# A change to a kernel

A Trainium2 kernel in raw Bass. Each change is traced through the code before it is run; then its result is given, and at the end why.

## The inputs

From the reference program:

~~~python
D_MODEL = 1024
BATCH = 1
SEQ = 512
DEPTH = 2
N_META = 16
POOL_WIDTH = D_MODEL // 2
POOL_WINDOWS = (2, 4, 8, 16)
POOL_GROUPS = len(POOL_WINDOWS)
POOL_GROUP_DIM = POOL_WIDTH // POOL_GROUPS
N_HEADS = 8
QK_NOPE_DIM = 64
QK_ROPE_DIM = 32
QK_HEAD_DIM = QK_NOPE_DIM + QK_ROPE_DIM
V_HEAD_DIM = 64
MLA_WIDTH = N_HEADS * V_HEAD_DIM
KV_LORA_RANK = 256
Q_LORA_RANK = 768
ROPE_THETA = 10000.0
NORM_EPS = 1e-6
Q_BLOCK = 128
MASK_VALUE = -1e30
IN_SPLITS = (POOL_WIDTH, POOL_WIDTH, Q_LORA_RANK, KV_LORA_RANK, QK_ROPE_DIM, MLA_WIDTH, D_MODEL, D_MODEL)
D_IN = sum(IN_SPLITS)
IN_SPLIT_POINTS = tuple(int(v) for v in np.cumsum(IN_SPLITS)[:-1])
DEPTH_2 = 1
N_ATTN_HEADS = 8
SUB_HEAD_DIM = 64
V_HEAD_DIM_2 = 2 * SUB_HEAD_DIM
ATTN_WIDTH = N_ATTN_HEADS * V_HEAD_DIM_2
LAMBDA_BASE = 0.8
LAMBDA_AMP = 0.6
LAMBDA_RATE = 0.3
LRU_WIDTH = 1024
LRU_BLOCKS = 8
LRU_BLOCK_DIM = LRU_WIDTH // LRU_BLOCKS
CONV_WIDTH = 4
CONV_PAD_LEFT = (CONV_WIDTH - 1) // 2
LRU_C = 8.0
def setup_inputs(seed=0):
    out = dict(first_inputs(seed))
    for name, value in second_inputs(seed + 1).items():
        if name != "x":
            out[name + "_2"] = value
    return out
def setup_inputs(seed=0):
    import zlib
    import numpy as np
    out = dict(_drawn_inputs(seed))
    spreads = {}
    factors = {'norm_gain': 3.384,
     'pool_scale': 7.432,
     'q_a_norm_gain': 8.0,
     'kv_a_norm_gain': 8.0,
     'q_norm_gain': 8.0,
     'k_norm_gain': 8.0,
     'b_gates_2': 47.126,
     'q_norm_gain_2': 24.272,
     'k_norm_gain_2': 12.934,
     'attn_subln_gain_2': 109.695,
     'lru_ba_2': 200.0,
     'lru_bi_2': 200.0,
     'norm2_gain_2': 9.779,
     'b_group_router_2': 34.634,
     'b_expert_router_2': 44.8,
     'norm1_gain_2': 3.254,
     'lambda_q1_2': 6.163,
     'lambda_k1_2': 5.797,
     'lambda_k2_2': 5.626,
     'conv_w_2': 27.728,
     'conv_b_2': 64.0,
     'lru_wa_2': 45.512,
     'lru_wi_2': 43.408,
     'lru_lambda_2': 41.824,
     'w_lru_o_2': 8.0}
    for name, (base, spread) in spreads.items():
        noise = np.random.default_rng([zlib.crc32(name.encode()), seed]).standard_normal(out[name].shape)
        drawn = base * np.exp(spread * noise) if base else spread * noise
        out[name] = __import__('jax').numpy.asarray(drawn.astype(out[name].dtype))
    for name, factor in factors.items():
        out[name] = (out[name] * factor).astype(out[name].dtype)
    return out
~~~

## The kernel

This version passes the check below. Parts that the changes do not touch are left out, as marked.

~~~python
import math
from contextlib import ExitStack
import numpy as np
import concourse.bass as bass
from concourse import mybir
from concourse.alu_op_type import AluOpType as ALU
F32 = mybir.dt.float32
I32 = mybir.dt.int32
F32R = mybir.dt.float32r
U32 = mybir.dt.uint32
ACT = mybir.ActivationFunctionType
AX = mybir.AxisListType
P = 128
D = 1024
DC = D // P
SEQ = 512
META = 16
T = META + SEQ
# ... lines 19 to 22 left out
NOPE, ROPE, VD = 64, 32, 64
QK = NOPE + ROPE
QR, KVR = 768, 256
QC, KC = QR // P, KVR // P
POOLW = 512
PG = POOLW // P
# ... lines 29 to 32 left out
PAD = 16
LV = 22
C_U, C_Z, C_Q, C_ROPE, C_ZM, C_GP, C_GM = 0, 512, 1024, 2048, 2080, 2592, 3616
R_L, R_A, R_B, R_R, R_S, R_X, R_M, R_W, R_P, R_Q, R_WT, R_END = (
    0, 80, 400, 720, 800, 824, 904, 968, 1032, 1112, 1176, 1184)
R_V = 1200
R_KEY, R_TOP, R_SLOT = R_A, R_A + 128, R_A + 132
R_SEL, R_TO = (R_B, R_B + 64), (R_B + 128, R_B + 192)
SLOTS = 3
SLOT_F = 4096
# ... lines 43 to 46 left out
K_TIE = K_BD + P
K_LT = K_TIE + 16
K_IOTA = K_LT + P
K_TOKEN = K_IOTA + P
K_FIRST = K_TOKEN + 4
K_ONES = K_FIRST + 16
OVER = 7
# ... lines 54 to 57 left out
S = SEQ
QT = S // P
# ... lines 60 to 65 left out
GROUPS, EPG = 4, 4
EXPERTS = GROUPS * EPG
# ... lines 68 to 111 left out
        self.layer, self.before = None, {}
    def mark(self, sem, label=None, by=1):
        if self.layer == 0:
            self.before.setdefault(sem.name, self.value.get(sem.name, 0))
        self.value[sem.name] = self.value.get(sem.name, 0) + by
        if label is not None:
            assert (sem.name, label, self.layer) not in self.marks, label
            self.marks[sem.name, label, self.layer] = (self.inside and self.inside[0], self.value[sem.name])
# ... lines 120 to 138 left out
    def at(self, sem, label, back=0):
        if self.known is None:
            return 1
        marks = self.known.marks
        if self.layer is not None and back and self.layer == 0:
            return self.known.before[sem.name]
        if self.layer is not None and (sem.name, label, self.layer) in marks:
            return marks[sem.name, label, self.layer - back][1]
        key = (sem.name, label, None)
        loop, v = marks[key if key in marks else (sem.name, label, LAYERS - 1)]
        return self._value(sem.name, loop, v, back)
    def slot(self, label):
        if self.known is None:
            return 0
        slots = self.known.slots
        return next(slots[label, x] for x in (self.layer, None, LAYERS - 1) if (label, x) in slots)
# ... lines 155 to 158 left out
def program(nc, a, out, known=None, debug=None):
    n = Counts(known)
    mark, at, now = n.mark, n.at, n.now
    with ExitStack() as ctx:
# ... lines 163 to 174 left out
        upad, upad_split = sb_split("upad", [P, PG, PAD + T])
        zp, zp_split = sb_split("zp", [P, PG, T])
        latent, latent_split = sb_split("latent", [P, QC + KC, T])
# ... lines 178 to 182 left out
        o, o_split = sb_split("o", [P, PG, T])
        trig, trig_split = sb_split("trig", [P, 2, T])
        const = sb("const", [P, K_TIE])
        ones = sb("ones", [P, P])
        vecs = sb("vecs", [P, LAYERS * LV])
        lv = sb("lv", [P, LV])
        small = sb("small", [P, 16])
# ... lines 190 to 197 left out
        logits = sb("logits", [P, QT, GROUPS + EXPERTS])
        rt = sb("rt", [P, 1, 8])
        rows_of = sb("rows_of", [P, EXPERTS + 1], U32)
# ... lines 201 to 204 left out
        def late(k, count):
            return rope_w[:, k - K_TIE:k - K_TIE + count]
# ... lines 207 to 210 left out
        flat = latent[:, :, :].rearrange("p c t -> p (c t)")
# ... lines 212 to 250 left out
        ident, mask = const[:, K_IDENT:K_IDENT + P], const[:, K_MASK:K_MASK + P]
        xr = hres[:, :, META:T]
        h2 = h[:, :, 0:S]
        inv2 = inv[:, META:T]
        mean_tok, eps_tok, scale_tok = (logits[:, 0, i * QT:(i + 1) * QT] for i in range(3))
        h2_low = [ring_split[:, LOW + c * T:LOW + c * T + S] for c in range(DC)]
        h2_up = [h_split[:, c, 0:S] for c in range(DC)]
        y_up = [latent_split[:, c, 0:S] for c in range(DC)]
        y_low = [zp_split[:, c, 0:S] if c < PG else o_split[:, c - PG, 0:S] for c in range(DC)]
# ... lines 260 to 266 stand in the diff
        v2 = workf[:, 0:QT * D].rearrange("p (j n) -> p j n", j=QT)
        merged = work[:, :, 0:S]
        lru_x = latent
        gelu = [zp[:, c, 0:S] if c < PG else o[:, c - PG, 0:S] for c in range(DC)]
# ... lines 271 to 280 left out
        PAIRS = 16
        x_tok = workf[:, 0:QT * D].rearrange("p (i d) -> p i d", i=QT)
# ... lines 283 to 290 stand in the diff
        kropef_split = krope_split[:, :, :].rearrange("p c t -> p (c t)")
        x_gath = [flat[:, i * D:(i + 1) * D] for i in range(2)]
        x_up = [flat_split[:, 2 * D:3 * D], vflat[:, 0:D]]
# ... lines 294 to 299 left out
        RAW, UPS, HALF_W = 5, 6, SLOT_F // 2
        raw = [ring[:, i * SLOT_F:(i + 1) * SLOT_F] for i in (2, 0, 1)] + [hres[:, :, :].rearrange("p c t -> p (c t)")[:, 0:SLOT_F],
                                                                              qkf[:, 0:SLOT_F]]
# ... lines 303 to 312 stand in the diff
        act_evacuated = sem("act_evacuated")
        dve_evacuated = sem("dve_evacuated")
        act_made = sem("act_made")
        dve_made = sem("dve_made")
        pool_made = sem("pool_made")
        dve_step = sem("dve_step")
# ... lines 319 to 334 left out
        y_zeroed = sem("y_zeroed")
        summed = sem("summed")
        raw_loaded = [sem(f"raw_loaded{i}") for i in range(RAW)]
        w_up_made = sem("w_up_made")
        w_low_made = sem("w_low_made")
        first_half = sem("first_half")
# ... lines 341 to 381 left out
        def rope_weight(of):
            return of[:, :].rearrange("p (k m) -> p k m", k=DC)
# ... lines 384 to 390 stand in the diff
        place2 = dict(zip(GRANULES2, PLACE2))
        def spent_by(name):
# ... lines 393 to 452 left out
        def weight_up(jobs_, i):
            _, name, _ = jobs_[i]
            places = places_up(jobs_)
# ... lines 456 to 482 left out
        granules = [("gate", 0), ("up", 0)]
# ... lines 484 to 487 left out
        def granule_done(i):
            kind, e = granules[i]
            return {"gate": "g", "up": "eu", "down": "y"}[kind], e
        def granule_half(i, half, of):
            k, m = (DC, HID) if granules[i][0] != "down" else (HID // P, D)
            x = up_half[(2 * i + half) % UPS] if of == "up" else \
                (raw_low if of == "low" else raw)[i % RAW][:, half * HALF_W:(half + 1) * HALF_W]
            return x.rearrange("p (k m) -> p k m", m=m)
# ... lines 496 to 501 left out
        def _(sp):
# ... lines 503 to 544 left out
            for i, name in enumerate(("lambda_q1_2", "lambda_k1_2", "lambda_q2_2", "lambda_k2_2")):
                sp.dma_start(lamt[:, i * SUB:(i + 1) * SUB], a[name].to_broadcast([P, SUB])).then_inc(rest_loaded, 16)
# ... lines 547 to 562 left out
            for n.layer in range(LAYERS):
                for i, (name, src) in enumerate(layer_granules(n.layer)):
                    if n.layer or i >= 4:
                        load_granule(i, name, src)
                    if n.layer == LAYERS - 1 and name == "gm2":
# ... lines 568 to 570 left out
                        for x, gains in enumerate(("q_norm_gain_2", "k_norm_gain_2")):
                            sp.dma_start(gain2[:, x, :], a[gains].to_broadcast([P, SUB])).then_inc(const_loaded, 16)
# ... lines 573 to 575 left out
            sp.dma_start(rope_w[:, 0:K_END - K_TIE], a["const"][:, K_TIE:K_END]).then_inc(late_loaded, 16)
# ... lines 577 to 609 left out
            for i, (kind, e) in enumerate(granules):
                slot = i % RAW
                if i == SLOTS:
                    for t in range(QT):
                        sp.wait_ge(act_evacuated, at(act_evacuated, ("h_tok", t)))
                        sp.dma_start(h_rows[t * P:(t + 1) * P, :], h_tok[:, t, :]).then_inc(h_stored, 16)
                if i >= RAW:
# ... lines 617 to 623 stand in the diff
                else:
                    sp.wait_ge(h_stored, 16 * QT)
                    sp.wait_ge(x_in[0], 16)
                sp.dma_start(raw[slot].rearrange("p (k m) -> p k m", k=DC if kind != "down" else HID // P),
                             a[f"w_expert_{kind}_2"][0, e].rearrange("(k p) n -> p k n", p=P))\
                    .then_inc(raw_loaded[slot], 16)
            sp.wait_ge(psum_filled, at(psum_filled, ("y", EXPERTS - 1)))
# ... lines 631 to 637 left out
            for i in range(QT):
                sp.wait_ge(combined, i + 1)
                sp.dma_start(out[0, i * P:(i + 1) * P, :], x_tok[:, i, :]).then_inc(stored, 16)
            sp.wait_ge(stored, 16 * QT)
            if debug is not None:
                sp.wait_ge(dve_evacuated, at(dve_evacuated, ("out2", DC - 1)))
# ... lines 644 to 646 left out
        def _(pe):
# ... lines 648 to 652 left out
            def accumulator(label, reader):
                slot = len(jobs) % ACCS
                if len(jobs) >= ACCS:
                    for x in jobs[-ACCS]:
                        released(*x)
                jobs.append([(label, reader, n.layer)])
                n.slots[label, n.layer] = slot
                return acc[:, slot, :, :]
            def done(ins, label):
                ins.then_inc(psum_filled, 1)
                mark(psum_filled, label)
            def keep_busy(dst, count, moved):
                for _ in range(count):
                    nc.tensor.matmul(dst, ones[:, :], moved, start=True, stop=True)
# ... lines 667 to 674 left out
            def product(label, reader, lhs, rhs, rows_=P, at_row=0, before=None):
                dst = accumulator(label, reader)
                for k, w in enumerate(lhs):
                    if before:
                        before(k)
                    for half in range(2):
                        ins = nc.tensor.matmul(dst[at_row:at_row + rows_, half, 0:HALF], w,
                                               rhs(k)[:, half * HALF:(half + 1) * HALF],
                                               start=(k == 0), stop=(k == len(lhs) - 1),
                                               skip_group_check=True)
                done(ins, label)
            def product_split(label, reader, up, low, before=None):
# ... lines 687 to 693 left out
                for k in range(last + 1):
                    if before:
                        before(k)
                    for half in range(2):
                        c = slice(half * HALF, (half + 1) * HALF)
                        for i, (w, x) in enumerate(((w1, up[k]), (w1, low[k]), (w0, up[k]))):
                            ins = nc.tensor.matmul(dst[0:rows_, half, 0:HALF], w[:, k, :], x[:, c],
                                                   start=(k == 0 and i == 0), stop=(k == last and i == 2),
                                                   skip_group_check=True)
                done(ins, label)
            def first_products():
                dst = [accumulator(("c", c), act_evacuated) for c in range(2)]
                for k in range(DC):
                    pe.wait_ge(dve_made, at(dve_made, ("hlow", k)))
                    for c in range(2):
# ... lines 709 to 711 left out
                        for half in range(2):
                            t = slice(half * HALF, (half + 1) * HALF)
                            for i, (w, x) in enumerate(((w1, h_up[k]), (w1, h_low[k]), (w0, h_up[k]))):
                                ins = nc.tensor.matmul(dst[c][:, half, 0:HALF], w[:, k, :], x[:, t],
                                                       start=(k == 0 and i == 0), stop=(k == DC - 1 and i == 2),
                                                       skip_group_check=True)
# ... lines 718 to 975 left out
            def lx_passes(step):
                for x in range(passes_to[step], passes_to[step + 1]):
# ... lines 978 to 986 left out
                    ins = nc.tensor.matmul(lx_at[-1], w[:, k, :], moved[k], start=x == 0, stop=x == LX_PASSES - 1,
                                           skip_group_check=True)
# ... lines 989 to 1031 left out
            def lru(u):
# ... lines 1033 to 1036 left out
                if d == 0:
                    pe.wait_ge(pool_made, at(pool_made, ("conv", c)))
# ... lines 1039 to 1062 left out
            def router_product(dst, k):
                pe.wait_ge(dve_made, at(dve_made, ("h3", k)))
                r = SPAN * (k % 4)
# ... lines 1066 to 1072 stand in the diff
                for c in range(DC):
                    ins = nc.tensor.transpose(dst[:, c * P:(c + 1) * P], xr[:, c, i * P:(i + 1) * P], ident)
                done(ins, ("x_tok", i))
            for m in range(DC):
                product3(("out2", m), dve_evacuated, m2_up, m2_low,
                         before=(lambda k: pe.wait_ge(dve_made, at(dve_made, ("m2low", k)))) if m == 0 else None)
                if m == DC - 3:
# ... lines 1080 to 1119 stand in the diff
            BANK = {"g": acc[:, 0, 0, :], "eu": acc[:, 0, 1, :], "ht": acc[:, 3, 0, :], "pick": acc[:, 3, 1, :]}
            TWO = {"xt": acc[:, 1, :, :], "y": acc[:, 2, :, :]}
            def turn_tokens(label, source):
# ... lines 1123 to 1132 left out
            def three(dst, up, low, w_up_, w_low_, start, stop):
                for i, (x, w) in enumerate(((up, w_up_), (low, w_up_), (up, w_low_))):
                    ins = nc.tensor.matmul(dst, x, w, start=start and i == 0, stop=stop and i == 2,
                                           skip_group_check=True)
                return ins
            def into_hidden(kind, e):
# ... lines 1139 to 1141 left out
                for half in range(2):
                    pe.wait_ge(w_low_made, 2 * i + half + 1)
# ... lines 1144 to 1147 left out
                    if half == 0:
                        ins.then_inc(first_half, 1)
# ... lines 1150 to 1154 left out
            def out_of_hidden(e):
                i = granule_no["down", e]
                hu, hl = (t.rearrange("p (k s) -> p k s", k=HID // P) for t in (ht_up, ht_low))
                for half in range(2):
                    pe.wait_ge(w_low_made, 2 * i + half + 1)
# ... lines 1160 to 1166 left out
                    if half == 0:
                        ins.then_inc(first_half, 1)
# ... lines 1169 to 1235 left out
                        ins = nc.tensor.matmul(BANK["pick"][:, 0:1], picks[0][:, i, :],
                                               late(K_TOKEN + i, 1), start=(i == 0), stop=(i == QT - 1))
# ... lines 1238 to 1250 left out
        def _(act):
# ... lines 1252 to 1263 left out
            nc.scalar.activation(cosT, krope[NOPE:QK, 1, :], ACT.Sin, scale=-1.0,
                                 bias=small[NOPE:QK, 0:1]).then_inc(act_made, 1)
# ... lines 1266 to 1529 left out
            def result2(label):
                act.wait_ge(psum_filled, at(psum_filled, label))
                return acc[:, n.slot((label)), 0, :]
            def evacuated(ins, label):
                ins.then_inc(act_evacuated, 1)
                mark(act_evacuated, label)
            def made(ins, label):
                ins.then_inc(act_made, 1)
                mark(act_made, label)
            def root2(label, dst, width):
                evacuated(nc.scalar.activation(dst, result2(label), ACT.Sqrt, scale=1.0 / width,
                                               bias=small[:, 1:2]), label)
# ... lines 1542 to 1595 left out
            for s in range(STEPS2):
                if s < len(items2):
# ... lines 1598 to 1602 left out
                    for c in range(2):
                        b = 2 * (s % 2) + c
                        ins = nc.scalar.activation(probs2[s % 3][c], acc[:, slot, c, :], ACT.Exp, scale=SCALE2,
                                                   bias=rt[:, 0, b:b + 1], accum_out=rt[:, 0, 4 + b:5 + b])
# ... lines 1607 to 1630 left out
            for c in range(DC + LAG):
# ... lines 1632 to 1634 left out
                if c >= LAG:
# ... lines 1636 to 1638 left out
                    elif i == 0:
                        act.wait_ge(pool_made, at(pool_made, ("conv", DC - 1)))
# ... lines 1641 to 1644 left out
            for c in range(DC):
                act.wait_ge(pool_made, at(pool_made, ("lgs", c)))
                made(nc.scalar.activation(gelu[c], gelu[c], ACT.Gelu_apprx_tanh), ("gelu", c))
            def lru_gates(u):
# ... lines 1649 to 1658 left out
                evacuated(nc.scalar.activation(tmp[1], acc[:, slot, 1, :], ACT.Tanh, scale=0.5,
                                               bias=half_bias[:, b:b + 1]), ("lru", u))
                act.wait_ge(dve_made, at(dve_made, ("lru_z", u)))
                if u >= 4:
                    act.wait_ge(dve_made, at(dve_made, ("lru_y", lru_units[u - 4][1])))
# ... lines 1664 to 1670 left out
            def lru_upper(c):
                act.wait_ge(dve_made, at(dve_made, ("lru_y", c)))
# ... lines 1673 to 1698 left out
            for x, m in gl_yl[1:]:
                if x == "gl":
                    gate2(("gl", m), DC + m, DC + m)
                    if m > 1:
                        weights2_upper(job_no2["gl", m] + 2)
# ... lines 1704 to 1727 stand in the diff
                                               ACT.Copy), label)
            def gated(tag):
                act.wait_ge(psum_filled, at(psum_filled, ("g", tag)))
                act.wait_ge(dve_evacuated, at(dve_evacuated, ("ht", tag), back=1))
                evacuated(nc.scalar.activation(hid, acc[:, 0, 0, :], ACT.Silu), ("g", tag))
            def results(over, row):
                act.wait_ge(psum_filled, at(psum_filled, ("y", over)))
                act.wait_ge(y_stored, at(y_stored, ("y", over), back=1))
                evacuated(nc.scalar.activation(y_out, acc[:, 2, :, :].rearrange("p a b -> p (a b)"), ACT.Copy),
                          ("y", over))
                act.wait_ge(act_evacuated, at(act_evacuated, ("y", over)))
# ... lines 1739 to 1761 stand in the diff
                    act.wait_ge(psum_filled, at(psum_filled, ("eu", e - 2)))
                evacuated(nc.scalar.activation(x_up[e % 2], acc[:, 1, :, :].rearrange("p a b -> p (a b)"), ACT.Copy),
# ... lines 1764 to 1774 left out
            def expert_out(e):
                act.wait_ge(psum_filled, at(psum_filled, ("y", e)))
                if e:
                    act.wait_ge(y_main, 16 * e)
                evacuated(nc.scalar.activation(y_out, acc[:, 2, :, :].rearrange("p a b -> p (a b)"), ACT.Copy),
# ... lines 1780 to 1790 stand in the diff
                j = 2 * granule_no["gate", e + 1]
                weights_up(j + 2)
                weights_up(j + 3)
# ... lines 1794 to 1808 left out
            act.wait_ge(y_main, 16 * EXPERTS)
# ... lines 1810 to 1821 left out
        def _(dve):
# ... lines 1823 to 1828 left out
            def chain(ins):
                ins.then_inc(dve_step, 1)
                mark(dve_step)
                dve.wait_ge(dve_step, now(dve_step))
            def made(ins, label):
                ins.then_inc(dve_made, 1)
                mark(dve_made, label)
            def evacuated(ins, label):
                ins.then_inc(dve_evacuated, 1)
                mark(dve_evacuated, label)
# ... lines 1839 to 1906 left out
                evacuated(nc.vector.tensor_copy(sin_tok[:, :, half_:], src[:, 1, :, half_:]), "trig")
# ... lines 1908 to 2168 left out
            def result2(label):
                dve.wait_ge(psum_filled, at(psum_filled, label))
                return acc[:, n.slot((label)), 0, :]
# ... lines 2172 to 2348 left out
            for x, m in gl_yl[1:]:
# ... lines 2350 to 2353 left out
                weighed(("yl", m), ("gl", m), m, gate[:, m % 2, 0:S])
                dve.wait_ge(dve_evacuated, at(dve_evacuated, ("yl", m)))
# ... lines 2356 to 2381 stand in the diff
            evacuated(nc.vector.tensor_reduce(logits[:, :, :], src, AX.X, ALU.add), "logits_tok")
            dve.wait_ge(dve_evacuated, at(dve_evacuated, "logits_tok"))
            chain(tt(logits[:, :, :], logits[:, :, :], spread(inv_tok, GROUPS + EXPERTS), ALU.mult))
# ... lines 2385 to 2397 left out
            chain(nc.vector.tensor_reduce(R[:, R_R:R_R + 80], R[:, R_A:R_A + 320].rearrange("p (m j) -> p m j", j=4),
                                          AX.X, ALU.add))
            chain(nc.vector.tensor_reduce(R[:, R_S:R_S + 20], four, AX.X, ALU.max))
            made(tt(r(R_X, 20, 4), four, spread(R[:, R_S:R_S + 20], 4), ALU.subtract), "shifted")
# ... lines 2402 to 2407 stand in the diff
            chain(nc.vector.reciprocal(R[:, R_S:R_S + 20], R[:, R_S:R_S + 20]))
# ... lines 2409 to 2440 stand in the diff
                    dve.wait_ge(psum_filled, at(psum_filled, ("eu", e - 2)))
                evacuated(tt(x_low[e % 2], acc[:, 1, :, :].rearrange("p a b -> p (a b)"), x_up[e % 2].bitcast(F32),
                             ALU.subtract), ("xt", e))
# ... lines 2444 to 2447 left out
            def hidden_low(e):
                dve.wait_ge(act_evacuated, at(act_evacuated, ("ht", e)))
# ... lines 2450 to 2460 stand in the diff
                j = 2 * granule_no["gate", e + 1]
                weights_low(j + 2)
                weights_low(j + 3)
# ... lines 2464 to 2475 left out
            places = r(R_Q, QT, 16)
# ... lines 2477 to 2528 left out
            with dve.If(tiles > 0):
                with dve.Fori(0, tiles) as k:
# ... lines 2531 to 2536 left out
                    dve.wait_ge(psum_filled, at(psum_filled, ("pick", "+")))
                    made(nc.vector.tensor_copy(rows_of[:, 0:1], acc[:, 3, 1, 0:1]), ("rows_of", "+"))
# ... lines 2539 to 2552 left out
        def _(pool):
            nc.gpsimd.memset(vrows2, 0.0).then_inc(pool_step, 1)
            mark(pool_step)
            nc.gpsimd.memset(vrows, 0.0).then_inc(pool_made, 1)
# ... lines 2557 to 2559 left out
            def chain(ins):
                ins.then_inc(pool_step, 1)
                mark(pool_step)
                pool.wait_ge(pool_step, now(pool_step))
# ... lines 2564 to 2579 left out
            def low_part(dst, src, up, of, label):
                pool.wait_ge(act_made, at(act_made, of))
                nc.gpsimd.tensor_tensor(dst, src, up.bitcast(F32), ALU.subtract).then_inc(pool_made, 1)
# ... lines 2583 to 2587 left out
            for n.layer in range(LAYERS):
                pool.wait_ge(square_sum, at(square_sum, "sum", back=1))
                for c in range(1, QC + KC):
# ... lines 2591 to 2602 left out
                    else:
                        ins.then_inc(pool_made, 1)
# ... lines 2605 to 2609 left out
                for g in range(PG):
# ... lines 2611 to 2629 left out
                    ins.then_inc(pool_made, 1)
                    mark(pool_made, ("window", g))
                for i in range(len(JOBS_B)):
                    weights_low_part(JOBS_B, i)
                    if i == 1 and n.layer == LAYERS - 1:
                        nc.gpsimd.memset(o[:, :, 0:META], 0.0).then_inc(pool_made, 1)
# ... lines 2636 to 2641 left out
            def weights2_lower(i):
                label, name, j = JOBS_2[i]
                pool.wait_ge(act_made, at(act_made, ("wup",) + label))
                nc.gpsimd.tensor_tensor(columns2(name, j, ring_split), columns2(name, j), weight2_up(i).bitcast(F32),
                                        ALU.subtract).then_inc(pool_made, 1)
                mark(pool_made, ("wlow",) + label)
            for c in range(DC):
# ... lines 2649 to 2652 left out
                else:
                    pool.wait_ge(pool_made, at(pool_made, ("conv", c - 1)))
# ... lines 2655 to 2664 left out
                nc.gpsimd.tensor_tensor(lru_x[:, c, 0:S], y, z, ALU.add).then_inc(pool_made, 1)
                mark(pool_made, ("conv", c))
            for c in range(DC):
                pool.wait_ge(act_evacuated, at(act_evacuated, ("lg", c)))
                nc.gpsimd.tensor_tensor(gelu[c], gelu[c], inv2, ALU.mult).then_inc(pool_made, 1)
                mark(pool_made, ("lgs", c))
            pool.wait_ge(dve_made, at(dve_made, ("lru_y", DC - 1)))
            chain(nc.gpsimd.memset(padf[:, 0:D], 0.0))
# ... lines 2673 to 2680 stand in the diff
                nc.gpsimd.indirect_dma_start(x_gath[e % 2], None, h_rows,
                                             bass.IndirectOffsetOnAxis(rows_of[:, e:e + 1], 0)).then_inc(x_in[e % 2], 16)
            pool.wait_ge(dve_made, at(dve_made, "over"))
            tiles = pool.value_load(over_i[0:1, 0:1], min_val=0, max_val=OVER)
            with pool.If(tiles > 0):
                with pool.Fori(0, tiles) as k:
                    n.enter("over", k, 1)
                    pool.wait_ge(dve_made, at(dve_made, ("rows_of", "+")))
                    pool.sem_inc(held, 1)
                    nc.gpsimd.indirect_dma_start(x_gath[0], None, h_rows,
                                                 bass.IndirectOffsetOnAxis(rows_of[:, 0:1], 0)).then_inc(x_gathered, 16)
# ... lines 2692 to 2725 left out
~~~

## The check

Each version is built for the chip and then run in the instruction-level simulator with its race detector on. The run must end, and the outputs must be finite and agree with the reference within bounds. A version can fail by a data race, a semaphore race, a deadlock, NaN or inf, wrong values, a read of memory that it has not written, or a refusal by the build. The simulator fills memory that was never written with NaN and refuses most reads of bytes that still belong to an earlier tile. The race detector takes semaphore waits and drains, with what follows from them, as order. Queue order serves between TensorE's matmuls and transposes, except in the row-tile case below; on another engine it does not order a compute instruction's write after an earlier compute instruction's read, whatever the distance. It also counts as data races, when nothing orders them, two engines on one PSUM bank and 32-partition quadrant, reads included; two matmuls from different row tiles of one tiling mode into one bank and quadrant; and two Pool instructions in which different Q7 cores both read or both write the same 16 partitions, the cores being counted from each operand's start partition. A wait on an engine's compute instruction covers its earlier compute instructions. Most reads of SBUF or PSUM bytes last written under another tensor's name are refused, padding included.

## Change 1, to the kernel above

~~~diff
--- before.py
+++ after.py
@@ -260,7 +260,7 @@
         m2_up = [qk_split[:, c, 0:S] for c in range(DC)]
         m2_low = [work_split[:, c, 0:S] for c in range(DC)]
         logits_row = v[:, 0, :]
-        squared_tok = [flat[:, i * D:(i + 1) * D] for i in range(QT)]
+        squared2 = [latent[:, c, 0:S] for c in range(DC)]
         inv_tok = rt[:, 0, 0:QT]
         q2, k2 = qk[:, 0:DC, 0:S], qk[:, DC:, 0:S]
         workf = work[:, :, :].rearrange("p c t -> p (c t)")
@@ -283,8 +283,9 @@
         h_tok = qkf[:, 0:QT * D].rearrange("p (i d) -> p i d", i=QT)
         returned = qkf[:, 0:8 * D].rearrange("p (i d) -> p i d", i=8)
         zpf = zp[:, :, :].rearrange("p c t -> p (c t)")
-        picks = [trig[:, :, :].rearrange("p c t -> p (c t)")[:, i * 512:(i + 1) * 512]
-                 .rearrange("p (i s) -> p i s", i=QT) for i in range(2)]
+        picks, picks_whole = ([x[:, :, :].rearrange("p c t -> p (c t)")[:, i * 512:(i + 1) * 512]
+                               .rearrange("p (i s) -> p i s", i=QT) for i in range(2)] for x in (trig, trig_split))
+        R_whole = o_split[:, :, :].rearrange("p c t -> p (c t)")
         vtok = v[:, :, :].rearrange("p c t -> p (c t)")
         flat_split = latent_split[:, :, :].rearrange("p c t -> p (c t)")
         kropef = krope[:, :, :].rearrange("p c t -> p (c t)")
@@ -303,10 +304,11 @@
         raw_low = [ring_split[:, i * SLOT_F:(i + 1) * SLOT_F] for i in (2, 0, 1)] \
             + [x[:, :, :].rearrange("p c t -> p (c t)")[:, 0:SLOT_F] for x in (hres_split, qk_split)]
         h_halves, qk_halves = (x[:, :, :].rearrange("p c t -> p (c t)") for x in (h_split, qk_split))
-        up_half = [h_halves[:, 0:HALF_W], h_halves[:, HALF_W:2 * HALF_W],
-                   qk_halves[:, DC * T:DC * T + HALF_W], qk_halves[:, DC * T + HALF_W:DC * T + 2 * HALF_W],
+        up_half = [qk_halves[:, DC * T:DC * T + HALF_W], qk_halves[:, DC * T + HALF_W:DC * T + 2 * HALF_W],
                    zp_split[:, :, :].rearrange("p c t -> p (c t)")[:, 0:HALF_W],
-                   upad_split[:, :, :].rearrange("p c t -> p (c t)")[:, 0:HALF_W]]
+                   upad_split[:, :, :].rearrange("p c t -> p (c t)")[:, 0:HALF_W],
+                   h_halves[:, 0:HALF_W], h_halves[:, HALF_W:2 * HALF_W]]
+        EARLY_SPLITS = 4
         R = o[:, :, :].rearrange("p c t -> p (c t)")
         acc = ctx.enter_context(nc.psum_tensor("acc", [P, ACCS, 2, 512], F32))
         psum_filled = sem("psum_filled")
@@ -384,7 +386,7 @@
         GRANULES2 = ([f"{x}{i}" for x in ("q", "k", "v", "lx", "lg") for i in range(4)]
                      + ["lru0", "ga0", "ao0", "ga1", "ao1", "ga2", "lru1", "ao2", "ga3", "ao3", "gl0", "lo0", "gl1",
                         "lo1", "gl2", "lo2", "gl3", "lo3", "xo0", "xo1", "xo2", "xo3"])
-        PLACE2 = [0, 1, 2, 3] * 5 + [0, 1, 2, 3, 1, 2, 0, 3, 1, 2, 3, 0, 1, 2, 3, 0, 1, 2, 3, 0, 1, 2]
+        PLACE2 = [0, 1, 2, 3] * 5 + [0, 1, 2, 3, 1, 2, 0, 3, 1, 2, 3, 0, 1, 2, 0, 3, 1, 2, 0, 1, 3, 2]
         WIDE = 2 * P
         COLS2 = {f"{x}{i}": 1024 * j + WIDE * i
                  for j, x in enumerate(("q", "k", "v", "lx", "lg", "ga", "gl")) for i in range(4)}
@@ -617,7 +619,7 @@
                     label = granule_done(i - RAW)
                     sp.wait_ge(psum_filled, at(psum_filled, label))
                 elif slot < SLOTS:
-                    sp.wait_ge(psum_filled, at(psum_filled, (("gl", DC - 1), ("out2", 5), ("out2", DC - 1))[slot]))
+                    sp.wait_ge(psum_filled, at(psum_filled, (("gl", DC - 1), ("out2", 3), ("out2", DC - 1))[slot]))
                 elif slot == SLOTS:
                     sp.wait_ge(psum_filled, at(psum_filled, ("x_tok", QT - 1)))
                     sp.wait_ge(dve_made, at(dve_made, ("h3", DC - 1)))
@@ -1066,7 +1068,7 @@
                 return nc.tensor.matmul(dst[r:r + GROUPS + EXPERTS, 0, :], router[:, k, :], h2[:, k, :], start=(k < 4),
                                         stop=(k >= 4), skip_group_check=True)
             def x_turn(i):
-                dst = accumulator(("x_tok", i), dve_evacuated if i < QT - 1 else act_evacuated)
+                dst = accumulator(("x_tok", i), act_evacuated)
                 dst = dst.rearrange("p a b -> p (a b)")
                 if i == 0:
                     pe.wait_ge(dve_evacuated, at(dve_evacuated, ("out2", DC - 1)))
@@ -1080,40 +1082,49 @@
                     to_logits = accumulator("logits", dve_evacuated)
                     for k in range(4):
                         router_product(to_logits, k)
-            x_turn(0)
             for k in range(4, DC):
                 ins = router_product(to_logits, k)
             done(ins, "logits")
-            x_turn(1)
+            def norm_sums():
+                dst = accumulator("ss_2", act_evacuated)
+                pe.wait_ge(pool_made, at(pool_made, "norm_sum"))
+                pe.wait_ge(act_made, at(act_made, ("sq2", DC - 1)))
+                for i in range(QT):
+                    for x in (squared2[0], squared2[DC - 1]):
+                        ins = nc.tensor.matmul(dst[:, 0, i:i + 1], x[:, i * P:(i + 1) * P], ones[:, 0:1],
+                                               start=x is squared2[0], stop=x is not squared2[0])
+                done(ins, "ss_2")
+            def h_turn(i):
+                dst = accumulator(("h_tok", i), act_evacuated).rearrange("p a b -> p (a b)")
+                for c in range(DC):
+                    ins = nc.tensor.transpose(dst[:, c * P:(c + 1) * P], h2[:, c, i * P:(i + 1) * P], ident)
+                done(ins, ("h_tok", i))
+            norm_sums()
+            h_turn(0)
             dst = accumulator("logits_tok", dve_evacuated)
             pe.wait_ge(dve_evacuated, at(dve_evacuated, "logits"))
             for i in range(QT):
                 ins = nc.tensor.transpose(dst[:, 0, i * P:(i + 1) * P], logits_row[:, i * P:(i + 1) * P], ident)
             done(ins, "logits_tok")
-            x_turn(2)
-            x_turn(3)
+            for i in range(1, QT):
+                h_turn(i)
             for i in range(QT):
-                dst = accumulator(("h_tok", i), act_evacuated).rearrange("p a b -> p (a b)")
-                for c in range(DC):
-                    ins = nc.tensor.transpose(dst[:, c * P:(c + 1) * P], h2[:, c, i * P:(i + 1) * P], ident)
-                done(ins, ("h_tok", i))
+                x_turn(i)
+            dst = accumulator("places", dve_evacuated)
+            keep_busy(dst[:, 1, 0:256], 2, const[:, 0:256])
             pe.wait_ge(dve_made, at(dve_made, "chosen"))
-            dst = accumulator("places", dve_evacuated)
-            chosen = R[:, R_M:R_M + 64]
-            for i in range(QT):
-                for j in range(i + 1):
-                    lhs = late(K_LT, P) if j == i else ones[:, :]
-                    nc.tensor.matmul(dst[:, 0, 16 * i:16 * i + 16], lhs, chosen[:, 16 * j:16 * j + 16],
-                                     start=(j == 0), stop=(j == i))
-            for j in range(QT):
-                ins = nc.tensor.matmul(dst[:, 0, 64:80], ones[:, :], chosen[:, 16 * j:16 * j + 16],
-                                       start=(j == 0), stop=(j == QT - 1))
+            chosen = R[:, R_M:R_M + 80]
+            for shift in range(QT + 1):
+                ins = nc.tensor.matmul(dst[:, 0, 16 * shift:80], ones[:, :] if shift else late(K_LT, P),
+                                       chosen[:, 0:80 - 16 * shift], start=(shift == 0), stop=(shift == QT),
+                                       skip_group_check=True)
             done(ins, "places")
             dst = accumulator("rows_of", dve_evacuated)
             for j in range(2):
                 pe.wait_ge(dve_made, at(dve_made, ("pick", j)))
                 for i in range(QT):
-                    ins = nc.tensor.matmul(dst[:, 0, 0:EXPERTS], picks[j][:, i, :], R[:, R_TO[j] + 16 * i:R_TO[j] + 16 * i + 16],
+                    ins = nc.tensor.matmul(dst[:, 0, 0:EXPERTS], picks_whole[j][:, i, :],
+                                           R_whole[:, R_TO[j] + 16 * i:R_TO[j] + 16 * i + 16],
                                            start=(j == 0 and i == 0), stop=(j == 1 and i == QT - 1))
             done(ins, "rows_of")
             drained()
@@ -1704,24 +1715,49 @@
                 else:
                     weights2_upper(job_no2["yl", m] + 2)
                     merged2_upper(m)
+            def weights_up(j):
+                if j >= 2 * len(granules):
+                    return
+                i, half = divmod(j, 2)
+                if half == 0:
+                    act.wait_ge(raw_loaded[i % RAW], 16 * (i // RAW + 1))
+                if j < 2:
+                    act.wait_ge(dve_made, at(dve_made, ("lru_y", DC - 1)))
+                elif j == 2:
+                    act.wait_ge(psum_filled, at(psum_filled, ("yl", DC - 1)))
+                elif j == 3:
+                    act.wait_ge(y_zeroed, 16 * OVER)
+                elif j < UPS:
+                    act.wait_ge(psum_filled, at(psum_filled, "logits"))
+                    act.wait_ge(psum_filled, at(psum_filled, ("h_tok", QT - 1)))
+                elif j >= UPS and half:
+                    act.wait_ge(psum_filled, at(psum_filled, granule_done((j - UPS) // 2)))
+                elif j >= UPS:
+                    act.wait_ge(first_half, (j - UPS) // 2 + 1)
+                nc.scalar.activation(granule_half(i, half, "up"), granule_half(i, half, "raw"), ACT.Copy)\
+                    .then_inc(w_up_made, 1)
             for m in range(DC):
                 weights2_upper(job_no2["out2", m] + 2)
-            nc.scalar.activation(small[:, 14:15], small[:, 1:2], ACT.Sqrt)
+                if m >= 3 and m - 3 < EARLY_SPLITS:
+                    weights_up(m - 3)
+                act.wait_ge(dve_evacuated, at(dve_evacuated, ("out2", m)))
+                made(nc.scalar.activation(squared2[m], xr[:, m, :], ACT.Square), ("sq2", m))
+                if m == DC - 2:
+                    nc.scalar.activation(small[:, 14:15], small[:, 1:2], ACT.Sqrt)
             def both(label):
                 act.wait_ge(psum_filled, at(psum_filled, label))
                 return acc[:, n.slot((label)), :, :].rearrange("p a b -> p (a b)")
+            act.wait_ge(psum_filled, at(psum_filled, "ss_2"))
+            evacuated(nc.scalar.activation(inv_tok, acc[:, n.slot(("ss_2")), 0, 0:QT], ACT.Sqrt, scale=1.0 / D,
+                                           bias=small[:, 1:2]), "ss_2")
+            act.wait_ge(dve_made, at(dve_made, "inv_tok"))
             for i in range(QT):
-                made(nc.scalar.activation(squared_tok[i], both(("x_tok", i)), ACT.Square, accum_out=inv_tok[:, i:i + 1]), ("sq2", i))
-            act.wait_ge(act_made, at(act_made, ("sq2", QT - 1)))
-            made(nc.scalar.activation(inv_tok, inv_tok, ACT.Sqrt, scale=1.0 / D, bias=small[:, 1:2]), "ss_2")
-            evacuated(nc.scalar.activation(x_tok[:, QT - 1, :], both(("x_tok", QT - 1)), ACT.Copy), ("x_tok", QT - 1))
+                evacuated(nc.scalar.activation(h_tok[:, i, :], both(("h_tok", i)), ACT.Copy, scale=inv_tok[:, i:i + 1]),
+                          ("h_tok", i))
+            for i in range(QT):
+                evacuated(nc.scalar.activation(x_tok[:, i, :], both(("x_tok", i)), ACT.Copy), ("x_tok", i))
             act.wait_ge(dve_made, at(dve_made, "shifted"))
             made(nc.scalar.activation(R[:, R_X:R_X + 80], R[:, R_X:R_X + 80], ACT.Exp), "shares")
-            for i in range(QT):
-                if i == 0:
-                    act.wait_ge(dve_made, at(dve_made, "inv_tok"))
-                evacuated(nc.scalar.activation(h_tok[:, i, :], both(("h_tok", i)), ACT.Copy, scale=inv_tok[:, i:i + 1]),
-                          ("h_tok", i))
             def turned(label):
                 act.wait_ge(psum_filled, at(psum_filled, label))
                 evacuated(nc.scalar.activation(x_exp, acc[:, 1, :, :].rearrange("p a (k s) -> p (a k) s", s=P),
@@ -1739,23 +1775,6 @@
                 act.sem_inc(held, 1)
                 act.dma_start(y_rows[bass.ds(row, P), :], y_out).then_inc(y_stored, 16)
                 mark(y_stored, ("y", over), 16)
-            def weights_up(j):
-                if j >= 2 * len(granules):
-                    return
-                i, half = divmod(j, 2)
-                if half == 0:
-                    act.wait_ge(raw_loaded[i % RAW], 16 * (i // RAW + 1))
-                if j < 2:
-                    act.wait_ge(psum_filled, at(psum_filled, "logits"))
-                    act.wait_ge(psum_filled, at(psum_filled, ("h_tok", QT - 1)))
-                elif j == 5:
-                    act.wait_ge(y_zeroed, 16 * OVER)
-                elif j >= UPS and half:
-                    act.wait_ge(psum_filled, at(psum_filled, granule_done((j - UPS) // 2)))
-                elif j >= UPS:
-                    act.wait_ge(first_half, (j - UPS) // 2 + 1)
-                nc.scalar.activation(granule_half(i, half, "up"), granule_half(i, half, "raw"), ACT.Copy)\
-                    .then_inc(w_up_made, 1)
             def expert_turned(e):
                 act.wait_ge(psum_filled, at(psum_filled, ("xt", e)))
                 if e >= 2:
@@ -1780,11 +1799,9 @@
                           ("y", e))
                 act.wait_ge(act_evacuated, at(act_evacuated, ("y", e)))
                 act.dma_start(y_rows[e * P:(e + 1) * P, :], y_out).then_inc(y_main, 16)
-            for j in range(4):
+            for j in range(EARLY_SPLITS, UPS):
                 weights_up(j)
             expert_turned(0)
-            for j in range(4, 6):
-                weights_up(j)
             expert_turned(1)
             expert_gated(0)
             for e in range(EXPERTS - 1):
@@ -2356,26 +2373,29 @@
                 made(tt(merged[:, m, :], merged[:, m, :], gate[:, m % 2, 0:S], ALU.add), ("mg2", m))
                 weights2_lower(job_no2["yl", m] + 2)
                 merged2_lower(m)
+            def weights_low(j):
+                i, half = divmod(j, 2)
+                dve.wait_ge(w_up_made, j + 1)
+                nc.vector.tensor_tensor(granule_half(i, half, "low"), granule_half(i, half, "raw"),
+                                        granule_half(i, half, "up").bitcast(F32), ALU.subtract).then_inc(w_low_made, 1)
             for m in range(DC):
                 evacuated(stt(out=xr[:, m, :], in0=result2(("out2", m)), scalar=0.5, in1=xr[:, m, :],
                               op0=ALU.mult, op1=ALU.add), ("out2", m))
                 dve.wait_ge(dve_evacuated, at(dve_evacuated, ("out2", m)))
                 made(ts(h2[:, m, :], xr[:, m, :], vec2[:, V_N2 + m:V_N2 + m + 1], None, ALU.mult), ("h3", m))
                 weights2_lower(job_no2["out2", m] + 2)
+                if m >= 3 and m - 3 < EARLY_SPLITS:
+                    weights_low(m - 3)
+                if m == DC - 2:
+                    nc.vector.memset(R[:, R_M + 64:R_M + 80], 0.0)
+                    nc.vector.memset(rows_of[:, EXPERTS:], 0)
             def r(at_, *dims):
                 x = R[:, at_:at_ + math.prod(dims)]
                 return x if len(dims) == 1 else x.rearrange("p (a b) -> p a b", a=dims[0])
             def spread(x, count):
                 return x.unsqueeze(2).to_broadcast([P, x.shape[1], count])
             evacuated(nc.vector.tensor_copy(logits_row, result2("logits")), "logits")
-            def x_copy(i):
-                dve.wait_ge(act_made, at(act_made, ("sq2", i)))
-                slot = n.slot(("x_tok", i))
-                evacuated(nc.vector.tensor_copy(x_tok[:, i, :], acc[:, slot, :, :].rearrange("p a b -> p (a b)")),
-                          ("x_tok", i))
-            for i in range(QT - 1):
-                x_copy(i)
-            dve.wait_ge(act_made, at(act_made, "ss_2"))
+            dve.wait_ge(act_evacuated, at(act_evacuated, "ss_2"))
             made(nc.vector.reciprocal(inv_tok, inv_tok), "inv_tok")
             dve.wait_ge(dve_made, at(dve_made, "inv_tok"))
             src = result2("logits_tok").rearrange("p (i g n) -> p i n g", i=QT, g=4)[:, :, 0:GROUPS + EXPERTS, :]
@@ -2402,6 +2422,26 @@
             chain(ts(R[:, R_R:R_R + 16], R[:, R_R:R_R + 16], 0.5, None, ALU.is_lt))
             chain(ts(R[:, R_R + 16:R_R + 80], R[:, R_R + 16:R_R + 80], 1.5, None, ALU.is_lt))
             made(tt(r(R_M, 16, 4), r(R_R + 16, 16, 4), spread(R[:, R_R:R_R + 16], 4), ALU.mult), "chosen")
+            dve.wait_ge(dve_made, at(dve_made, "chosen"))
+            ids = late(K_FIRST, 16).unsqueeze(1).to_broadcast([P, QT, 16])
+            chain(tt(r(R_KEY, QT, 16), r(R_M, QT, 16), ids, ALU.mult))
+            chain(nc.vector.tensor_reduce(R[:, R_TOP:R_TOP + 4], r(R_KEY, QT, 16), AX.X, ALU.max))
+            chain(tt(r(R_SEL[0], QT, 16), r(R_KEY, QT, 16), spread(R[:, R_TOP:R_TOP + 4], 16), ALU.is_equal))
+            chain(tt(R[:, R_SEL[1]:R_SEL[1] + 64], R[:, R_M:R_M + 64], R[:, R_SEL[0]:R_SEL[0] + 64], ALU.subtract))
+            by_choice = [P, 2, QT, 16]
+            chain(tt(R_whole[:, R_TO[0]:R_TO[0] + 128].rearrange("p (j i e) -> p j i e", j=2, i=QT),
+                     R[:, R_SEL[0]:R_SEL[0] + 128].rearrange("p (j i e) -> p j i e", j=2, i=QT),
+                     late(K_TOKEN, 4).unsqueeze(1).unsqueeze(3).to_broadcast(by_choice), ALU.mult))
+            src = result2("places")
+            chain(tt(r(R_KEY, 2, 64), r(R_SEL[0], 2, 64), src[:, 0:64].unsqueeze(1).to_broadcast([P, 2, 64]), ALU.mult))
+            chain(nc.vector.tensor_reduce(R[:, R_SLOT:R_SLOT + 8], r(R_KEY, 8, 16), AX.X, ALU.add))
+            def pick(dst, place):
+                iota = late(K_IOTA, P).unsqueeze(1).to_broadcast([P, QT, P])
+                return tt(dst, iota, place.to_broadcast([P, QT, P]), ALU.is_equal)
+            for j in range(2):
+                made(pick(picks_whole[j], R[:, R_SLOT + 4 * j:R_SLOT + 4 * j + 4].unsqueeze(2)), ("pick", j))
+            evacuated(nc.vector.tensor_copy(R[:, R_P:R_P + 80], src[:, 0:80]), "places")
+            evacuated(nc.vector.tensor_copy(rows_of[:, 0:EXPERTS], result2("rows_of")[:, 0:EXPERTS]), "rows_of")
             dve.wait_ge(act_made, at(act_made, "shares"))
             chain(tt(R[:, R_X + 16:R_X + 80], R[:, R_X + 16:R_X + 80], R[:, R_R + 16:R_R + 80], ALU.mult))
             chain(nc.vector.tensor_reduce(R[:, R_S:R_S + 20], r(R_X, 20, 4), AX.X, ALU.add))
@@ -2409,32 +2449,8 @@
             chain(tt(r(R_S + 4, 4, 4), r(R_S + 4, 4, 4), spread(R[:, R_S:R_S + 4], 4), ALU.mult))
             chain(tt(r(R_W, 16, 4), r(R_X + 16, 16, 4), spread(R[:, R_S + 4:R_S + 20], 4), ALU.mult))
             chain(tt(R[:, R_W:R_W + 64], R[:, R_W:R_W + 64], R[:, R_M:R_M + 64], ALU.mult))
-            ids = late(K_FIRST, 16).unsqueeze(1).to_broadcast([P, QT, 16])
-            chain(tt(r(R_KEY, QT, 16), r(R_M, QT, 16), ids, ALU.mult))
-            chain(nc.vector.tensor_reduce(R[:, R_TOP:R_TOP + 4], r(R_KEY, QT, 16), AX.X, ALU.max))
-            chain(tt(r(R_SEL[0], QT, 16), r(R_KEY, QT, 16), spread(R[:, R_TOP:R_TOP + 4], 16), ALU.is_equal))
-            chain(tt(R[:, R_SEL[1]:R_SEL[1] + 64], R[:, R_M:R_M + 64], R[:, R_SEL[0]:R_SEL[0] + 64], ALU.subtract))
-            tokens = spread(late(K_TOKEN, 4), 16)
-            for j in range(2):
-                chain(tt(r(R_TO[j], QT, 16), r(R_SEL[j], QT, 16), tokens, ALU.mult))
-            src = result2("places")
-            evacuated(nc.vector.tensor_copy(R[:, R_P:R_P + 80], src[:, 0:80]), "places")
-            dve.wait_ge(dve_evacuated, at(dve_evacuated, "places"))
-            def pick(dst, place):
-                iota = late(K_IOTA, P).unsqueeze(1).to_broadcast([P, QT, P])
-                return tt(dst, iota, place.to_broadcast([P, QT, P]), ALU.is_equal)
-            for j in range(2):
-                chain(tt(R[:, R_KEY:R_KEY + 64], R[:, R_SEL[j]:R_SEL[j] + 64], R[:, R_P:R_P + 64], ALU.mult))
-                chain(nc.vector.tensor_reduce(R[:, R_SLOT + 4 * j:R_SLOT + 4 * j + 4], r(R_KEY, QT, 16), AX.X, ALU.add))
-                made(pick(picks[j], R[:, R_SLOT + 4 * j:R_SLOT + 4 * j + 4].unsqueeze(2)), ("pick", j))
-            evacuated(nc.vector.tensor_copy(rows_of[:, 0:EXPERTS], result2("rows_of")[:, 0:EXPERTS]), "rows_of")
-            dve.wait_ge(dve_evacuated, at(dve_evacuated, "rows_of"))
-            made(nc.vector.memset(rows_of[:, EXPERTS:], 0), "rows_of")
-            def weights_low(j):
-                i, half = divmod(j, 2)
-                dve.wait_ge(w_up_made, j + 1)
-                nc.vector.tensor_tensor(granule_half(i, half, "low"), granule_half(i, half, "raw"),
-                                        granule_half(i, half, "up").bitcast(F32), ALU.subtract).then_inc(w_low_made, 1)
+            for j in range(EARLY_SPLITS, UPS):
+                weights_low(j)
             def expert_low(e):
                 dve.wait_ge(act_evacuated, at(act_evacuated, ("xt", e)))
                 if e >= 2:
@@ -2450,11 +2466,7 @@
                 if e:
                     dve.wait_ge(psum_filled, at(psum_filled, ("y", e - 1)))
                 evacuated(tt(ht_low, acc[:, 3, 0, :], ht_up.bitcast(F32), ALU.subtract), ("ht", e))
-            for j in range(4):
-                weights_low(j)
             expert_low(0)
-            for j in range(4, 6):
-                weights_low(j)
             expert_low(1)
             expert_hidden(0)
             for e in range(EXPERTS - 1):
@@ -2673,8 +2685,17 @@
             for k in range(OVER):
                 pool.dma_start(y_rows[(EXPERTS + k) * P:(EXPERTS + k + 1) * P, :], padf[:, 0:D])\
                     .then_inc(y_zeroed, 16)
+            for c in range(1, DC - 1):
+                if c == 1:
+                    pool.wait_ge(act_made, at(act_made, ("sq2", 0)))
+                pool.wait_ge(act_made, at(act_made, ("sq2", c)))
+                ins = nc.gpsimd.tensor_tensor(squared2[0], squared2[0], squared2[c], ALU.add)
+                if c < DC - 2:
+                    chain(ins)
+            ins.then_inc(pool_made, 1)
+            mark(pool_made, "norm_sum")
             pool.wait_ge(h_stored, 16 * QT)
-            pool.wait_ge(dve_made, at(dve_made, "rows_of"))
+            pool.wait_ge(dve_evacuated, at(dve_evacuated, "rows_of"))
             for e in range(EXPERTS):
                 if e >= 2:
                     pool.wait_ge(psum_filled, at(psum_filled, ("xt", e - 2)))
~~~

### Trace

**1. The hunks, in order.**
- `squared2` is eight chunks of `latent`, replacing four rows of `flat`.
- `picks_whole` and `R_whole` are the float32r forms of `trig` and `o`.
- `up_half` is reordered: two qk upper halves, zp, upad, then two h halves. `EARLY_SPLITS = 4`.
- `PLACE2` has a new tail, and SP's wait for raw slot 1 becomes ("out2", 3).
- PE: `x_turn` moves after `h_turn`. `norm_sums` is new. "places" takes 5 matmuls and "rows_of" reads the float32r forms.
- Act: four weight splits and the squares enter the out2 loop. Act copies every x_tok, and "ss_2" moves to act_evacuated.
- DVE: four low splits and one memset move early, one memset is new, selection comes before the shares, and `x_copy` goes.
- Pool: a chain adds the squares, and the rows_of wait changes semaphore.

**2. Ring places.** Does SP load raw[1] over weights still in use? A granule is 8 × 256 = 2048 floats and a ring slot 4096, so raw[1] (ring slot 0) fits places 0 and 1, and raw[2] places 2 and 3. The old tail put xo1 in 0 and xo2 in 1, which matches the old wait on ("out2", 5). The new tail puts xo0 in 0, xo1 in 1, xo2 in 3 and xo3 in 2. Each granule serves two m, so ("out2", 3) ends places 0 and 1, and ("out2", DC - 1) ends 2 and 3. Of the moved ones, gl2 follows lo0, lo2 follows gl0, xo0 follows gl2, xo1 follows gl3, and xo2 follows lo2. Each earlier occupant is consumed well before the later one is needed. The body of `spent_by` is left out.

**3. Early splits.** Act runs j = 0..3 at m = 3..6.
- j = 0, 1 write qk from 8 × 528 = 4224 to 8320, inside 16 × 528 = 8448. `m2_up` and `h_tok` end by 4224. The wait is ("lru_y", 7). The places of the out2 upper weights are left out, so their distance from this range cannot be printed.
- j = 2 writes zp 0:2048, which holds y_low 0..3. PE read those in yl, and `("yl", DC - 1)` is waited for.
- j = 3 writes upad after `y_zeroed` reaches 112, the old guard of that buffer.
- j = 4, 5 write h after "logits" and ("h_tok", 3), the last readers of h2.

DVE waits `w_up_made` at j + 1 in the same order 0..5, so the counts match.

**4. Can the early splits block?** At m = 5 Act waits for raw_loaded[1], and SP needs out2 3. Act has already made the upper weights up to out2 7 at that point. Its x_tok and h_tok work is not needed by out2 3. Raw slots 0 to 2 load before SP's `i == SLOTS` wait on h_tok. No cycle appears.

**5. Squares.** Act waits for `dve_evacuated` of ("out2", m) before writing `latent`, and that follows every yl product reading y_up. Pool adds c = 1..6 into chunk 0: it waits for sq2 0 first, chains c = 1..5, and c = 6 increments pool_made. PE adds chunks 0 and 7, so all eight are counted once. The column groups run in sequence; a start clears the bank's bits, not the finished columns' data. `latent` and `ones` are both float32. The later x_gath and x_up writes follow PE's ss_2 through h_tok or rows_of.

**6. Accumulators, four in rotation.** The sequence is out2 5, logits, out2 6, out2 7, ss_2, h0, logits_tok, h1, h2, h3, x0, x1, x2, x3, places, rows_of.
- ss_2 needs out2 5, h0 needs logits, h1 needs out2 7 and h2 needs ss_2.
- x0 needs logits_tok, and x3 needs h3.
- places needs x0 and rows_of needs x1.

Act evacuates ss_2, then waits for inv_tok. DVE makes that right after ss_2, since "logits" is already evacuated. Act copies h0..h3 and x0..x3 before it waits for "shifted", so in this sequence PE does not depend on the shares. DVE reaches rows_of before it waits for shares. This closes without a cycle.

**7. hres.** SP loads raw[3] over xr. Act's Square is a new reader. SP waits for ("x_tok", 3), and PE had waited for ("sq2", 7) in `norm_sums`, so the square is ordered first.

**8. Places arithmetic.** `chosen` is R 904:984. Columns 968:984 are zeroed at m = 6. That is o chunk 1, offsets 440 to 456, i.e. y_low 5, whose products precede out2 6. Shift 0 writes 0:80 with K_LT; shift 1 adds chosen 0:64 to 16:80; shift 4 adds chosen 0:16 to 64:80. Block i gets its own prefix plus all earlier blocks, and block 4 gets 0 plus all four. One start covers all columns. R_W is rewritten only after DVE has seen rows_of filled. `keep_busy` uses half 1, another bank.

**9. Selection.** R_SEL is 400:528 and R_TO 528:656, so both pairs are contiguous. R_KEY's 128 columns are 80:208, R_TOP starts at 208 and R_SLOT covers 212:220, with no overlap. The eight sums are ordered (j, i), and `R_SLOT + 4 * j` picks the right ones. The product reads only one PSUM tensor, which the Trainium skill's PSUM page allows. The token product has three free dimensions; the VectorE operand page names three 3-D patterns for that form, which fits if partitions are counted apart.

**10. Float32r rows.** Does rounding spoil the row numbers? Picks are 0 or 1 and tokens stay within 512, so few mantissa bits are needed. Both operands are written through the split names, so the producer has the reader's dtype. The overflow path keeps float32 `picks[0]` with `late`.

**11. Removed waits.** The wait on dve_evacuated "places" goes, but later `chain` waits cover that copy before R_P is used. Pool waits for dve_evacuated "rows_of", which also covers the early memset. Act's x_tok copies precede PE's `drained()` and so the expert results. Whether an omitted line still asks for a dropped label cannot be seen.

**12. Weighing.** No printed line gives a fault. The riskiest new access is Act's early write of `up_half[0]` and `up_half[1]` in qk's upper half. Against lru data it is closed by `act.wait_ge(dve_made, at(dve_made, ("lru_y", DC - 1)))`; the unseen weight places leave some doubt. Next is the three-dimensional broadcast. The forecast is a pass.

Verdict before the run: it passes the check (chance of passing: 77 in 100).

### Result

The version passed the check. It also gave the right result on a Trainium2 chip.

## Why change 1 passed

A near version failed with a data race:

~~~text
RaceCondition: Single-core race (core 0)
READ(o) without proper synchronization with prior op WRITE(o) which is DVE instruction #1496, but this READ is only synchronized with DVE instructions through #1495.
Prior Instruction I-18747 : DVE TensorTensor wait:S[dve_step]>=535 out=[dt.float32@o_set+904:[[2112, 128], [1, 64]]] in=[dt.float32@o_set+736:[[2112, 128], [1, 64]], dt.float32@o_set+720:[[2112, 128], [1, 16], [0, 4]]] op=AluOpType.mult  update:S[dve_made]++1
[cut]
~~~

From that version to this one:

~~~diff
--- before.py
+++ after.py
@@ -2423,4 +2423,5 @@
             chain(ts(R[:, R_R + 16:R_R + 80], R[:, R_R + 16:R_R + 80], 1.5, None, ALU.is_lt))
             made(tt(r(R_M, 16, 4), r(R_R + 16, 16, 4), spread(R[:, R_R:R_R + 16], 4), ALU.mult), "chosen")
+            dve.wait_ge(dve_made, at(dve_made, "chosen"))
             ids = late(K_FIRST, 16).unsqueeze(1).to_broadcast([P, QT, 16])
             chain(tt(r(R_KEY, QT, 16), r(R_M, QT, 16), ids, ALU.mult))
~~~

The place that the near version shows to be fragile is the seam after `"chosen"`. `made` increments `dve_made` but, unlike `chain`, does not wait. In the kernel before the change, all of the shares work but its last product, which itself reads R_M, stood between that write of R_M and its DVE readers, and each `chain` there waited on a later DVE instruction, which covers the earlier ones.

The change moves the selection directly behind the write. Its first operation, `chain(tt(r(R_KEY, QT, 16), r(R_M, QT, 16), ids, ALU.mult))`, reads the 64 columns just written. Only the added `dve.wait_ge(dve_made, at(dve_made, "chosen"))` orders the two.

The near version lacks exactly that line. Its message names the write: a DVE multiply to `o_set+904`, 64 columns, from `o_set+736` and `o_set+720`, updating `dve_made`. That is the `"chosen"` product, since R_M is 904, R_R + 16 is 736 and R_R is 720. The read is ordered only through DVE #1495, while the write is #1496. The reader is cut off, so the R_KEY product is the likely one.

The rule comes from the check: semaphore waits and drains, with what follows from them, give order. The Trainium skill's VectorE page agrees that its automatic pipeline flush does not make a same-engine read after write safe. The check reported no fault in the other new accesses, some of whose guards stand in lines left out, and this version also ran correctly on a chip.

The trace in hindsight. The outcome was right, but no step checks the place the near run exposes. Step 9 tests the selection's column ranges and shapes, and step 11 the removed waits; neither asks what orders the R_M write before the R_KEY read, nor quotes the new wait on "chosen".

The recount holds for the ring places, the qk range 4224 to 8320, the accumulator rotation, columns 904:984 and the R_KEY, R_TOP and R_SLOT ranges.

Steps 2 and 3 left the body of `spent_by` and the places of the out2 upper weights open, step 9 the three-dimensional broadcast, step 10 assumed token values that are not printed, and step 11 left dropped labels open. The pass settles these for the simulator's check; the chip run shows a right result.

To carry over. When a VectorE block is moved directly behind the instruction that makes its input, check for a wait on that instruction's own increment, because the waits of the block that used to stand between them no longer cover the write.
